# A change to a kernel

A Trainium2 kernel in raw Bass. Each change is traced through the code before it is run; then its result is given, and at the end why.

## The inputs

From the reference program:

~~~python
D_MODEL = 1024
BATCH = 1
SEQ = 1024
DEPTH = 2
DEC_BATCH = 1
DEC_SEQ = 64
PAST_LEN = 2048
CHUNK = 64
N_EVEN = (DEPTH + 1) // 2
N_ODD = DEPTH // 2
HEAD_DIM = 64
Q_BLOCK = 128
LN_EPS = 1e-5
ALPHA = (2 * DEPTH) ** 0.25
BETA = (8 * DEPTH) ** -0.25
D_FF = 4 * D_MODEL
A_HEADS = 8
A_KV_HEADS = 2
A_GROUP = A_HEADS // A_KV_HEADS
WINDOW = 128
WIN_CHUNKS = WINDOW // CHUNK
B_HEADS = 8
B_WIDTH = B_HEADS * HEAD_DIM
W_LORA = 64
A_LORA = 64
G_LORA = 128
B_COLS = 3 * B_WIDTH + W_LORA + A_LORA + G_LORA
RWKV_GN_EPS = 64e-5
C_HEADS = 4
C_VDIM = 2 * HEAD_DIM
C_WIDTH = C_HEADS * C_VDIM
D_HEADS = 8
D_KV_HEADS = 2
D_GROUP = D_HEADS // D_KV_HEADS
IDX_HEADS = 8
IDX_DIM = 64
TOPK_MAX = 256
EVEN_SPLIT = [A_HEADS * HEAD_DIM, A_KV_HEADS * HEAD_DIM, A_KV_HEADS * HEAD_DIM, B_COLS]
COLS_E = sum(EVEN_SPLIT)
COLS_O = sum(ODD_SPLIT)
D_MIX_E = A_HEADS * HEAD_DIM + B_WIDTH
D_MIX_O = C_WIDTH + D_HEADS * HEAD_DIM
kernel_name = 'chunk_streaming_hybrid_encoder_step'
~~~

The reference program's inputs, by name, type and shape:

~~~text
x_prompt: float32 [1, 1024, 1024]
x_sample: float32 [1, 64, 1024]
cache_a_k: float32 [1, 1, 128, 2, 64]
cache_a_v: float32 [1, 1, 128, 2, 64]
state_b_shift: float32 [1, 1, 1, 1792]
state_b_wkv: float32 [1, 1, 8, 64, 64]
cache_c_k: float32 [1, 1, 2048, 4, 2, 64]
cache_c_v: float32 [1, 1, 2048, 4, 128]
cache_d_k: float32 [1, 1, 2048, 2, 64]
cache_d_v: float32 [1, 1, 2048, 2, 64]
cache_d_kidx: float32 [1, 1, 2048, 64]
w_in_even: float32 [1, 1024, 2560]
sink_a: float32 [1, 8]
mu_b: float32 [1, 1792]
w0_b: float32 [1, 512]
w_up_b: float32 [1, 64, 512]
a0_b: float32 [1, 512]
a_up_b: float32 [1, 64, 512]
g_up_b: float32 [1, 128, 512]
k_k_b: float32 [1, 512]
k_a_b: float32 [1, 512]
r_k_b: float32 [1, 8, 64]
lnx_g_b: float32 [1, 512]
lnx_b_b: float32 [1, 512]
w_out_even: float32 [1, 1024, 1024]
w_in_odd: float32 [1, 1024, 2888]
lam_q1_c: float32 [1, 64]
lam_k1_c: float32 [1, 64]
lam_q2_c: float32 [1, 64]
lam_k2_c: float32 [1, 64]
subln_g_c: float32 [1, 128]
w_out_odd: float32 [1, 1024, 1024]
ln_mix_g: float32 [2, 1024]
ln_mix_b: float32 [2, 1024]
ln_ffn_g: float32 [2, 1024]
ln_ffn_b: float32 [2, 1024]
w_ff_up: float32 [2, 1024, 4096]
w_ff_down: float32 [2, 4096, 1024]
~~~

## The kernel

This version passes the check below. Parts that the changes do not touch are left out, as marked.

~~~python
import math
import numpy as np
import concourse.bass as bass
from concourse import mybir
F32 = mybir.dt.float32
F32R = mybir.dt.float32r
F16 = mybir.dt.float16
BF16 = mybir.dt.bfloat16
ALU = mybir.AluOpType
ACT = mybir.ActivationFunctionType
AX = mybir.AxisListType
D = 1024
# ... lines 13 to 45 left out
for _n, _c in (("ident", 128), ("mean", 128), ("heads", 128), ("slopeC", 4), ("slopeD", 8), ("eps", 3),
# ... lines 47 to 52 left out
def constants():
# ... lines 54 to 61 left out
    put("mean", 1.0 / D)
# ... lines 63 to 85 left out
class Steps:
    def __init__(self, nc, name, steps):
        self.sem, self.steps, self.at = nc.alloc_semaphore(name), list(steps), 0
    def step(self, name):
        assert self.steps[self.at % len(self.steps)] == name, (name, self.steps[self.at % len(self.steps)])
        self.at += 1
        return self.sem, 1
    def done(self, t, name):
        return t * len(self.steps) + self.steps.index(name) + 1
    def rounds(self, t):
        return t * len(self.steps)
# ... lines 97 to 126 left out
class Ring:
# ... lines 128 to 141 left out
        arena = self.m.arena
# ... lines 143 to 150 left out
    def split(self, dve, at, fills, u, first):
# ... lines 152 to 158 left out
        nc.vector.tensor_tensor(rounded(m, low), low, rounded(m, high), ALU.subtract).then_inc(self.weights_split, 1)
    def multiply(self, pe, at, u, x_high, x_low, ready=None):
        nc, m = self.m.nc, self.m
        pe.wait_ge(self.weights_split, at + (self.pieces + u + 1))
        low, high = self.low[:, u % SLOTS], self.high[:, u % HIGHS]
        for k in range(8):
            if ready:
                ready(k)
            terms = ((low, x_high), (high, x_low), (high, x_high))
            for n, (w, x) in enumerate(terms):
                for b in range(NB):
                    out = (u % 2) * 2048 + b * 512
                    last = nc.tensor.matmul(
                        m.ps[:, out:out + TB], rounded(m, w)[:, k, :], rounded(m, x(k))[:, b * TB:(b + 1) * TB],
                        start=(k == 0 and n == 0), stop=(k == 7 and n == 2), skip_group_check=True)
        last.then_inc(self.used, 1)
def linear(m, name, tiles, loads, ndma, parts, operand, evacuate, on_vector=False, then=None, norm=None):
    nc = m.nc
    per = 4
    rounds = tiles // per
    ring = m.linears.begin(m.ring, ndma, tiles, tiles)
    high = m.high.rearrange("p (k t) -> p k t", k=8)
    with nc.Block() as block:
        @block.sync
        def _(sp):
            def fill(i, first):
                for u in range(per):
                    ring.load(sp, i * per, u, first, lambda slot: loads(i, u, slot))
# ... lines 187 to 194 stand in the diff
        @block.tensor
        def _(pe):
            if norm:
                norm.tensor(pe)
            def multiply(i, first):
                for u in range(per):
                    if norm and first and u == 1:
                        norm.scales_read(pe)
                    if not first or u >= 2:
                        pe.wait_ge(ring.freed, i * per + (ring.tiles + u - 1))
                    ready = (lambda k: pe.wait_ge(ring.x_split, ring.operands + k + 1)) if first and u == 0 else None
                    ring.multiply(pe, i * per, u, lambda k: high[:, k, :], operand, ready)
            repeat(pe, [(0, 1), (1, rounds)], multiply)
        def leave(engine, i, u):
            engine.wait_ge(ring.used, i * per + (ring.pieces + u + 1))
            evacuate(engine, i * per + u, linear_out(m, u % 2)).then_inc(ring.freed, 1)
            if then:
                engine.wait_ge(ring.freed, i * per + (ring.tiles + u + 1))
                then(i * per + u)
        @block.scalar
        def _(act):
            if norm:
                norm.scalar(act, ring, high)
            else:
                for k in range(8):
                    nc.scalar.activation(rounded(m, high[:, k, :]), operand(k), ACT.Copy).then_inc(ring.x_high, 1)
            if on_vector:
                for u in range(tiles):
                    act.wait_ge(ring.freed, ring.tiles + u + 1)
                    square_tile(m, m.x[:, u, :], u)
            else:
                repeat(act, [(0, 1), (1, rounds)], lambda i, first: [leave(act, i, u) for u in range(per)])
        @block.vector
        def _(dve):
            if norm:
                norm.vector(dve, ring, high, lambda: ring.split(dve, 0, 0, 0, True))
            def body(i, first):
                for u in range(per):
                    if not (norm and first and u == 0):
                        ring.split(dve, i * per, i, u, first)
                    if first and u == 0 and not norm:
                        for k in range(8):
                            dve.wait_ge(ring.x_high, ring.operands + k + 1)
                            nc.vector.tensor_tensor(rounded(m, operand(k)), operand(k), rounded(m, high[:, k, :]),
                                                    ALU.subtract)\
# ... lines 240 to 335 left out
    linear(m, name, 8, loads, 3, [(0, 1), (1, 2)], mixed, add_residual(m), on_vector=True,
           then=lambda tile: sum_tile(m, m.x[:, tile, :], tile))
def mlp(m, layer, norm):
    nc = m.nc
    QUARTERS = FF // D
    up = weight_view(m.io["w_ff_up"][layer])
    down = m.io["w_ff_down"][layer].rearrange("(r p) c -> p r c", p=128)
    w = m.work
    m.acc, high, hidden, hidden_high = (m.arena[:, w + n * 8 * T:w + (n + 1) * 8 * T]
                                        .rearrange("p (k t) -> p k t", k=8) for n in range(4))
    assert w + 32 * T + RING <= m.limit
    ring = m.linears.begin(w + 32 * T, 2, 64, 0)
    relu, added, squared, hidden_rounded, hidden_split, residual = m.mlp_sems
    had = layer * FF // 128
    quarters = [(0, 1), (1, QUARTERS)]
    place_sums(m, high[:, 0:4, :])
    with nc.Block() as block:
        @block.sync
        def _(sp):
            def fill(q, first):
                for u in range(8):
                    ring.load(sp, q * 16, u, first,
                              lambda slot: halves(slot, up[:, :, ds(q * D + 128 * u, 128)]))
                for u in range(8):
                    ring.load(sp, q * 16, 8 + u, first,
                              lambda slot: halves(slot, down[:, ds(q * 8, 8), 128 * u:128 * u + 128]))
# ... lines 362 to 368 stand in the diff
                    .then_inc(residual, 1)
            for u in range(8):
                sum_square(m, u)
        @block.tensor
        def _(pe):
            norm.tensor(pe)
            def multiply(q, first):
                for u in range(8):
                    if first and u == 1:
                        norm.scales_read(pe)
                    if u >= 2:
                        pe.wait_ge(relu, q * 8 + (had + u - 1))
                    elif not first:
                        pe.wait_ge(added, q * 8 + (had + u - 1))
                    ready = (lambda k: pe.wait_ge(ring.x_split, ring.operands + k + 1)) if first and u == 0 else None
                    ring.multiply(pe, q * 16, u, lambda k: high[:, k, :], lambda k: m.x[:, k, :], ready)
                for u in range(8):
                    if u >= 2:
                        pe.wait_ge(added, q * 8 + (had + u - 1))
                    else:
                        pe.wait_ge(relu, q * 8 + (had + 7 + u))
                    ready = (lambda k: pe.wait_ge(hidden_split, q * 8 + (had + k + 1))) if u == 0 else None
                    ring.multiply(pe, q * 16, 8 + u, lambda k: hidden_high[:, k, :], lambda k: hidden[:, k, :], ready)
            repeat(pe, quarters, multiply)
        @block.scalar
        def _(act):
            norm.scalar(act, ring, high)
            def square(q, first):
                for u in range(8):
                    act.wait_ge(ring.used, q * 16 + (ring.pieces + u + 1))
                    nc.scalar.activation(blocks(hidden[:, u, :]), linear_out(m, u % 2), ACT.Relu)\
                        .then_inc(relu, 1)
                    act.wait_ge(relu, q * 8 + (had + u + 1))
                    nc.scalar.activation(hidden[:, u, :], hidden[:, u, :], ACT.Square).then_inc(squared, 1)
            repeat(act, quarters, square)
            for u in range(8):
                act.wait_ge(added, (QUARTERS - 1) * 8 + had + u + 1)
                square_tile(m, m.acc[:, u, :], u)
        @block.vector
        def _(dve):
            def split_hidden(q, u):
# ... lines 410 to 412 left out
                nc.vector.tensor_tensor(rounded(m, hidden[:, u, :]), hidden[:, u, :],
                                        rounded(m, hidden_high[:, u, :]),
                                        ALU.subtract).then_inc(hidden_split, 1)
            def add(q, u):
                dve.wait_ge(ring.used, q * 16 + (ring.pieces + 9 + u))
                acc = blocks(m.acc[:, u, :])
                if isinstance(q, int) and q == 0:
                    dve.wait_ge(residual, layer * 8 + u + 1)
                    nc.vector.scalar_tensor_tensor(out=acc, in0=acc, scalar=ALPHA, in1=linear_out(m, u % 2),
                                                   op0=ALU.mult, op1=ALU.add).then_inc(added, 1)
                else:
                    nc.vector.tensor_tensor(acc, acc, linear_out(m, u % 2), ALU.add).then_inc(added, 1)
                if isinstance(q, int) and q == QUARTERS - 1:
                    dve.wait_ge(added, q * 8 + (had + u + 1))
                    sum_tile(m, m.acc[:, u, :], u)
            def body(q, first):
                for u in range(16):
                    if not (first and u == 0):
                        ring.split(dve, q * 16, q * 4, u, first)
                    if 1 <= u <= 8:
                        split_hidden(q, u - 1)
                    elif u:
                        add(q, u - 9)
                    elif not first:
                        add(q - 1, 7)
            norm.vector(dve, ring, high, lambda: ring.split(dve, 0, 0, 0, True))
# ... lines 439 to 454 stand in the diff
        self.diag = scratch[:, T:T + 1152].rearrange("p (t q) -> p t q", t=9)
        self.small = scratch[:, T + 1152:T + 1188].rearrange("p (v t) -> p v t", v=4)
        self.spots = [(b, o) for b in range(NB) for o in (0, 128, TB - 128)]
        self.sums = bank(m, 3)[:, 0:32].rearrange("p (v t) -> p v t", v=2)
    def tensor(self, pe):
        nc, m = self.m.nc, self.m
        for b in range(NB):
            last = nc.tensor.matmul(m.ps[:, b * 512:b * 512 + TB], m.c("mean"), m.sum[:, b * TB:(b + 1) * TB],
                                    start=True, stop=True)
        last.then_inc(*self.P.step("mean"))
        for v, total in enumerate((m.sum, m.square_sum)):
            for t, (b, o) in enumerate(self.spots):
                at = b * TB + o
                last = nc.tensor.matmul(self.sums[:, v, t:t + 1], total[:, at:at + 128], m.c("mean")[:, 0:1],
                                        start=True, stop=True)
        last.then_inc(*self.P.step("sums"))
        pe.wait_ge(self.V.sem, self.V.done(0, "diag"))
        for t, (b, o) in enumerate(self.spots):
            last = nc.tensor.matmul(m.ps[:, 2048 + b * 512 + o:2048 + b * 512 + o + 128], m.c("mean"),
                                    self.diag[:, t, :], start=True, stop=True)
        last.then_inc(*self.P.step("rstd"))
# ... lines 476 to 487 stand in the diff
        act.wait_ge(self.P.sem, self.P.done(0, "mean"))
        nc.scalar.activation(blocks(self.mean), linear_out(m, 0), ACT.Copy).then_inc(*self.A.step("copy"))
        act.wait_ge(self.P.sem, self.P.done(0, "sums"))
        nc.scalar.activation(self.small[:, 0, :], self.sums[:, 0, 0:9], ACT.Square).then_inc(*self.A.step("square"))
        act.wait_ge(self.V.sem, self.V.done(0, "positive"))
        nc.scalar.activation(self.small[:, 2, :], self.small[:, 1, :], ACT.Sqrt, bias=m.eps(0))\
            .then_inc(*self.A.step("std"))
        for k in range(8):
            act.wait_ge(self.V.sem, self.V.done(0, f"n{k}"))
            nc.scalar.activation(m.x[:, k, :], m.x[:, k, :], ACT.Identity, scale=m.col(self.gain + k),
                                 bias=m.col(self.shift + k)).then_inc(*self.G.step(f"g{k}"))
            if self.split:
                act.wait_ge(self.G.sem, self.G.done(0, f"g{k}"))
                nc.scalar.activation(rounded(m, high[:, k, :]), m.x[:, k, :], ACT.Copy).then_inc(ring.x_high, 1)
    def vector(self, dve, ring=None, high=None, early=None):
        nc, m = self.m.nc, self.m
        tt = nc.vector.tensor_tensor
        def centre(k):
# ... lines 506 to 513 stand in the diff
            dve.wait_ge(ring.x_high, ring.operands + k + 1)
            tt(rounded(m, m.x[:, k, :]), m.x[:, k, :], rounded(m, high[:, k, :]), ALU.subtract)\
                .then_inc(ring.x_split, 1)
        dve.wait_ge(self.A.sem, self.A.done(0, "copy"))
        for k in range(3):
            centre(k)
        dve.wait_ge(self.A.sem, self.A.done(0, "square"))
        tt(self.small[:, 1, :], self.sums[:, 1, 0:9], self.small[:, 0, :], ALU.subtract).then_inc(*self.V.step("var"))
        dve.wait_ge(self.V.sem, self.V.done(0, "var"))
        nc.vector.tensor_scalar(self.small[:, 1, :], self.small[:, 1, :], 0.0, None, ALU.max)\
            .then_inc(*self.V.step("positive"))
        centre(3)
        dve.wait_ge(self.A.sem, self.A.done(0, "std"))
        nc.vector.reciprocal(self.small[:, 3, :], self.small[:, 2, :]).then_inc(*self.V.step("inv"))
        dve.wait_ge(self.V.sem, self.V.done(0, "inv"))
        nc.vector.scalar_tensor_tensor(out=self.diag, in0=m.c("ident").unsqueeze(1).to_broadcast([128, 9, 128]),
                                       scalar=float(D), in1=self.small[:, 3, :].unsqueeze(2).to_broadcast([128, 9, 128]),
# ... lines 531 to 536 stand in the diff
            if self.split and k >= 2:
                low(k - 2)
        if self.split:
            low(6)
            low(7)
def start(m):
    nc, io = m.nc, m.io
    natural = m.arena[:, m.work:m.work + 9 * D].rearrange("p (t d) -> p t d", t=9)
    rows = m.arena[:, m.work + 9 * D:m.work + 9 * D + 128]
    consts = nc.alloc_semaphore("consts_loaded")
    params = nc.alloc_semaphore("params_loaded")
    prompt = nc.alloc_semaphore("prompt_loaded")
    sample = nc.alloc_semaphore("sample_loaded")
    sinks = m.sinks_loaded = nc.alloc_semaphore("sinks_loaded")
    cleared = nc.alloc_semaphore("rows_cleared")
    turned = nc.alloc_semaphore("turned")
    moved = nc.alloc_semaphore("turned_moved")
    by_rows = [("mu", io["mu_b"], 14), ("w0", io["w0_b"], 4), ("a0", io["a0_b"], 4), ("kk", io["k_k_b"], 4),
               ("ka", io["k_a_b"], 4), ("lnxg", io["lnx_g_b"], 4), ("lnxb", io["lnx_b_b"], 4),
               ("subln", io["subln_g_c"], 1)]
    with nc.Block() as block:
        @block.sync
        def _(sp):
            sp.dma_start(m.const, io["consts"][:, 0:m.nconst]).then_inc(consts, 16)
            sp.dma_start(natural[:, 0:8, :], io["x_prompt"][0].rearrange("(t p) d -> p t d", p=128))\
              .then_inc(prompt, 16)
            sp.dma_start(natural[0:TS, 8, :], io["x_sample"][0]).then_inc(sample, 16)
# ... lines 564 to 585 left out
        def _(dve):
            nc.vector.memset(m.om, 0.0)
            nc.vector.memset(rows, 0.0).then_inc(cleared, 1)
            nc.vector.memset(m.x[:, :, TE:T], 0.0)
            for t in range(9):
                n = 128 if t < 8 else TS
                dve.wait_ge(turned, t + 1)
                nc.vector.tensor_copy(m.x[:, :, t * 128:t * 128 + n],
                                      m.ps[:, (t % 2) * 1024:(t % 2) * 1024 + 1024]
                                      .rearrange("p (k t) -> p k t", k=8)[:, :, 0:n]).then_inc(moved, 1)
            dve.wait_ge(turned, 10)
            nc.vector.tensor_copy(m.cols, bank(m, 4)[:, 0:128]).then_inc(moved, 1)
# ... lines 598 to 614 left out
def window_attention(m):
# ... lines 616 to 627 left out
    top, low, total, sink_e, inv = (st[:, 8 * n:8 * n + 8] for n in range(5))
# ... lines 629 to 631 left out
    pre = Steps(nc, "a_pre_pe", [f"v{t}" for t in range(9)] + ["kc", "k7", "k8"])
    prev = Steps(nc, "a_pre_dve", [f"v{t}" for t in range(9)] + ["kc", "k7", "k8"])
    with nc.Block() as block:
        @block.sync
        def _(sp):
            sp.dma_start(kcache, io["cache_a_k"][0, 0].rearrange("s g d -> s (g d)")).then_inc(cached, 16)
            sp.dma_start(vn[:, 9, :], io["cache_a_v"][0, 0].rearrange("s g d -> s (g d)")).then_inc(cached, 16)
            rows = lambda o: o[0, 0].rearrange("s g d -> s (g d)")
            sp.dma_start(rows(io["a_k_s"])[0:64], io["cache_a_k"][0, 0, 64:128].rearrange("s g d -> s (g d)"))\
              .then_inc(stored, 16)
            sp.dma_start(rows(io["a_v_s"])[0:64], io["cache_a_v"][0, 0, 64:128].rearrange("s g d -> s (g d)"))\
              .then_inc(stored, 16)
            sp.wait_ge(prev.sem, prev.done(0, "k8"))
            sp.dma_start(rows(io["a_v_p"]), vn[:, 7, :]).then_inc(stored, 16)
            sp.dma_start(rows(io["a_v_s"])[64:128], vn[0:64, 8, :]).then_inc(stored, 16)
            sp.dma_start(rows(io["a_k_p"]), out_rows[:, 0, :]).then_inc(stored, 16)
            sp.dma_start(rows(io["a_k_s"])[64:128], out_rows[0:64, 1, :]).then_inc(stored, 16)
            sp.wait_ge(stored, 16 * 6)
        @block.gpsimd
        def _(pool):
            nc.gpsimd.memset(qz, 0.0)
            join(m, pool, m.joined)
        @block.tensor
        def _(pe):
            def turn(bk, src, n, name):
                nc.tensor.transpose(bank(m, bk)[0:n, 0:128], src, m.c("ident")).then_inc(*pre.step(name))
            for t in range(9):
                n = 128 if t < 8 else TS
                if t >= 4:
                    pe.wait_ge(prev.sem, prev.done(0, f"v{t - 4}"))
                turn(t % 4, vT[:, t * 128:t * 128 + n], n, f"v{t}")
            pe.wait_ge(cached, 32)
            turn(4, kcache, 128, "kc")
            turn(5, kT[:, TP - 128:TP], 128, "k7")
            turn(6, kT[:, TP:TE], TS, "k8")
        @block.vector
        def _(dve):
            for t in range(9):
                n = 128 if t < 8 else TS
                dve.wait_ge(pre.sem, pre.done(0, f"v{t}"))
                nc.vector.tensor_copy(vn[0:n, t, :], bank(m, t % 4)[0:n, 0:128]).then_inc(*prev.step(f"v{t}"))
            for name, bk, dst in (("kc", 4, kct), ("k7", 5, out_rows[:, 0, :]), ("k8", 6, out_rows[0:64, 1, :])):
                dve.wait_ge(pre.sem, pre.done(0, name))
                n = dst.shape[0]
                nc.vector.tensor_copy(dst, bank(m, bk)[0:n, 0:128]).then_inc(*prev.step(name))
    names = ("a_scores", "a_probs_turned", "a_out", "a_rows_turned", "a_q", "a_probs_moved", "a_rows_moved")
    PS, PT, PO, PU, AQ, AM, AU = (Steps(nc, n, [n]) for n in names)
    VP = Steps(nc, "a_logits", [f"logits{h}" for h in range(4)] + ["max", "top", "low"])
    VN = Steps(nc, "a_norm", ["sum", "inv", "norm"])
    AE = Steps(nc, "a_exps", [f"exp{h}" for h in range(4)] + ["sink"])
# ... lines 682 to 694 left out
    with nc.Block() as block:
        @block.sync
        def _(sp):
            sp.dma_start(io["x_kept"], m.arena[:, m.x_at:m.x_at + 8 * T]).then_inc(kept, 16)
            sp.wait_ge(kept, 16)
# ... lines 700 to 768 left out
        def _(dve):
            def prepare(t, g):
# ... lines 771 to 785 left out
                nc.vector.tensor_tensor(top[:, mine], m.sink[:, mine], low[:, mine], ALU.subtract)
                nc.vector.tensor_scalar(low[:, mine], low[:, mine], -1.0, None, ALU.mult).then_inc(*VP.step("low"))
            def normalise(t, g):
                u, mine = t * 2 + g, slice(4 * g, 4 * g + 4)
                dve.wait_ge(AE.sem, AE.done(u, "sink"))
                nc.vector.tensor_tensor(inv[:, mine], total[:, mine], sink_e[:, mine], ALU.add)\
                    .then_inc(*VN.step("sum"))
                dve.wait_ge(VN.sem, VN.done(u, "sum"))
                nc.vector.reciprocal(inv[:, mine], inv[:, mine]).then_inc(*VN.step("inv"))
                dve.wait_ge(VN.sem, VN.done(u, "inv"))
                ended(dve, PO, u)
                nc.vector.tensor_tensor(
                    on.rearrange("p (a g d) -> p g a d", a=4, g=2)[:, g],
                    bank(m, 6 + g)[:, 0:256].rearrange("p (a d) -> p a d", a=4),
                    inv[:, mine].unsqueeze(2).to_broadcast([128, 4, 64]), ALU.mult).then_inc(*VN.step("norm"))
# ... lines 801 to 839 left out
                    pe.wait_ge(VN.sem, VN.done(t * 2 + (g - 2), "norm"))
# ... lines 841 to 853 left out
                pe.wait_ge(VN.sem, VN.done(t * 2 + 1, "norm"))
# ... lines 855 to 874 left out
def rwkv_prepare(m):
# ... lines 876 to 889 left out
    sg, cum, before, tmp = (m.arena[:, w + n * T:w + n * T + T] for n in range(4))
# ... lines 891 to 896 left out
    S = Steps(nc, "b_shift_dve", ["edge"] + [f"t{j}" for j in range(3 * 14)] + ["last"])
    S2 = nc.alloc_semaphore("b_shift_turned")
    with nc.Block() as block:
        @block.sync
        def _(sp):
            sp.dma_start(wa_up[0:64], io["w_up_b"][0]).then_inc(loaded, 16)
            sp.dma_start(wa_up[64:128], io["a_up_b"][0]).then_inc(loaded, 16)
            sp.dma_start(m.g_up, io["g_up_b"][0]).then_inc(loaded, 16)
            sp.wait_ge(S.sem, S.done(0, "last"))
            for n, out in enumerate(("b_shift_p", "b_shift_s")):
                sp.dma_start(io[out][0, 0, 0].rearrange("(k p) -> k p", p=128), lastr[14 * n:14 * n + 14, :])\
                    .then_inc(stored, 16)
            sp.wait_ge(stored, 32)
        @block.vector
        def _(dve):
# ... lines 912 to 914 left out
            for a, b, at in spots:
                nc.vector.tensor_scalar(edge[:, a:b, 0], p[:, at:at + b - a, 0], -1.0, None, ALU.mult)
                last = nc.vector.tensor_tensor(edge[:, a:b, 1], m.cols[:, ROWS["shift"] + a:ROWS["shift"] + b],
                                               p[:, at:at + b - a, TP], ALU.subtract)
            last.then_inc(*S.step("edge"))
            dve.wait_ge(S.sem, S.done(0, "edge"))
            for j in range(14):
                x = p[:, 4 + j if j < 12 else 6 + j, :]
                d = diff[:, j % 2]
                nc.vector.tensor_tensor(d[:, 1:T], x[:, 0:T - 1], x[:, 1:T], ALU.subtract)\
# ... lines 925 to 933 left out
        def _(pe):
            pe.wait_ge(S.sem, S.done(0, "edge"))
            nc.tensor.transpose(bank(m, 0)[0:28, 0:128], lastc, m.c("ident")).then_inc(S2, 1)
# ... lines 937 to 939 left out
    P = Steps(nc, "b_pe", ["w", "a", "norm", "bonus"])
    V = Steps(nc, "b_dve", ["kk", "kk2", "cum", "before", "ak", "k", "rk", "rkk", "rnorm", "kkn", "bon", "b",
                            "A", "K", "B", "pc"])
    A = Steps(nc, "b_act", ["sg", "a", "norm", "e1", "e2", "e3"])
# ... lines 944 to 947 left out
    with nc.Block() as block:
        @block.tensor
        def _(pe):
            pe.wait_ge(loaded, 48)
            for h in range(4):
# ... lines 953 to 959 left out
                if h:
                    pe.wait_ge(A.sem, A.done(h - 1, "norm"))
# ... lines 962 to 966 left out
                pe.wait_ge(A.sem, A.done(h, "a"))
# ... lines 968 to 972 left out
        def _(act):
            for h in range(4):
# ... lines 975 to 980 left out
                nc.scalar.activation(blocks(sg), linear_out(m, 0), ACT.Sigmoid, bias=m.col(ROWS["w0"] + h))\
                    .then_inc(*A.step("sg"))
                act.wait_ge(P.sem, P.done(h, "a"))
                nc.scalar.activation(blocks(m.a[:, h]), linear_out(m, 1), ACT.Sigmoid,
                                     bias=m.col(ROWS["a0"] + h)).then_inc(*A.step("a"))
                act.wait_ge(P.sem, P.done(h, "norm"))
                nc.scalar.activation(blocks(tmp), linear_out(m, 0), ACT.Sqrt, bias=m.eps(1))\
                    .then_inc(*A.step("norm"))
                act.wait_ge(V.sem, V.done(h, "k"))
                nc.scalar.activation(e1, cum, ACT.Exp, scale=-DECAY).then_inc(*A.step("e1"))
                nc.scalar.activation(e2, e2, ACT.Exp, scale=-DECAY).then_inc(*A.step("e2"))
                nc.scalar.activation(e3, cum, ACT.Exp, scale=DECAY).then_inc(*A.step("e3"))
        @block.vector
        def _(dve):
# ... lines 995 to 999 left out
            for h in range(4):
# ... lines 1001 to 1006 left out
                dve.wait_ge(A.sem, A.done(h, "a"))
# ... lines 1008 to 1010 left out
                tt(e2, cum, sg, ALU.subtract).then_inc(*V.step("before"))
# ... lines 1012 to 1019 left out
                dve.wait_ge(A.sem, A.done(h, "norm"))
# ... lines 1021 to 1028 left out
                dve.wait_ge(A.sem, A.done(h, "e3"))
                after("b")
                tt(r[:, h], r[:, h], e1, ALU.mult)
                tt(kk, kk, e2, ALU.mult).then_inc(*V.step("A"))
# ... lines 1033 to 1036 left out
def rwkv_chunks(m):
    nc, io = m.nc, m.io
    room = {"spare": (m.chunk_at, m.limit), "x": (m.x_at, m.x_at + 8 * T)}
    handed = ("R", "A", "XT1", "LkT", "MbT", "MkT", "Vn", "Bn", "Kn")
# ... lines 1041 to 1049 left out
    S = slot["S"]
    block4 = {n: heads4(a) for n, a in slot.items()}
    p = m.p
    src = {"R": p[:, 4:8, :], "A": m.kk, "B": m.a, "K": p[:, 8:12, :], "V": p[:, 12:16, :]}
    LEVELS = (2, 4, 8, 16, 32)
    pairs = (("L", "A", "B"), ("LT", "B", "A"), ("LkT", "K", "A"), ("MbT", "B", "R"), ("MkT", "K", "R"))
# ... lines 1056 to 1058 left out
    banks.update(U=6, SA=7, S=6, Y=7)
    by_scalar = ("Vn", "Bn", "Kn")
    FP, SP = Steps(nc, "w_free_pe", free_steps), Steps(nc, "w_state_pe", ["U", "SA", "S", "Y"])
    FV = Steps(nc, "w_free_dve", ["L", "X1", "LT", "XT1m", "XT1", "LkT", "MbT", "T2", "MkT",
                                  "X2", "XT2"]
               + sum([[f"T{n}"] + ([f"X{n}"] if n < 32 else []) + [f"XT{n}"] for n in LEVELS[1:]], []))
    SV = Steps(nc, "w_state_dve", ["Sadd", "S"])
    FA = Steps(nc, "w_free_act", ["Vn", "Bn", "Kn"])
    CV, CA = Steps(nc, "w_copies_dve", ["R", "A"]), Steps(nc, "w_copies_act", ["B", "K", "V"])
    SA = Steps(nc, "w_state_act", ["U", "SA", "Y"])
# ... lines 1069 to 1082 left out
    def copies_vector(dve, t, odd, first):
# ... lines 1084 to 1086 left out
        halves_copy(nc.vector.tensor_copy, block4[f"A{odd}"], "A", t).then_inc(*CV.step("A"))
    def copies_scalar(act, t):
        def copy(out, in_):
            return nc.scalar.activation(out, in_, ACT.Copy)
        for name in ("B", "K", "V"):
            halves_copy(copy, block4[name], name, t).then_inc(*CA.step(name))
# ... lines 1093 to 1104 left out
                dve.wait_ge(SP.sem, SP.done(t - 1, "S"))
# ... lines 1106 to 1142 left out
    def chunk_scalar(act, t, odd, free, state, following):
        def copy(out, in_):
            return nc.scalar.activation(out, in_, ACT.Copy)
        def turned(name):
            if free:
                act.wait_ge(FP.sem, FP.done(t, name))
                copy(slot[f"{name}{odd}"], bank(m, banks[name])).then_inc(*FA.step(name))
        def through(name):
            if state:
                act.wait_ge(SP.sem, SP.done(t - 1, name))
                copy(slot[name], bank(m, banks[name])).then_inc(*SA.step(name))
# ... lines 1154 to 1160 left out
        if state:
# ... lines 1162 to 1164 left out
            copy(m.y[0:64, :, cols], y[0:64, :, 0:64])
            copy(m.y[64:128, :, cols], y[64:128, :, 64:128]).then_inc(*SA.step("Y"))
    def chunk_tensor(pe, t, odd, free, state, following):
# ... lines 1168 to 1189 left out
        def through(name):
            if not state:
                return
            if name == "U":
                pe.wait_ge(FV.sem, FV.done(t - 1, "XT32"))
                if not (isinstance(t, int) and t == 1):
                    pe.wait_ge(SV.sem, SV.done(t - 2, "S"))
                    pe.wait_ge(SA.sem, SA.done(t - 2, "Y"))
                product(SP, "U", (f"A{other}", "S"), (f"LkT{other}", f"Vn{other}"))
# ... lines 1199 to 1210 left out
        pe.wait_ge(CV.sem, CV.done(t, "A"))
        pe.wait_ge(CA.sem, CA.done(t, "V"))
# ... lines 1213 to 1219 left out
        for i, n in enumerate(LEVELS):
# ... lines 1221 to 1227 left out
            turned, source, passed = between[n]
            if turned:
                turn(turned, source)
# ... lines 1231 to 1253 left out
        def _(pool):
            for n in ("R0", "A0", "B", "K", "V", "S", "R1", "A1", "state_in"):
                nc.gpsimd.memset(slot[n], 0.0).then_inc(cleared, 1)
        @block.vector
        def _(dve):
            def before(engine):
                dve.wait_ge(cleared, 8)
                copies_vector(dve, 0, 0, True)
            def save(n):
                dve.wait_ge(st_turn, 2 * n + 1)
                nc.vector.tensor_copy(state_out, bank(m, 0)).then_inc(st_move, 1)
            def between(engine):
                save(0)
                dve.wait_ge(st_turn, 2)
                nc.vector.tensor_copy(S, bank(m, 1)).then_inc(st_move, 1)
            over_chunks(dve, chunk_vector, before, between)
            dve.wait_ge(stored, 32 * 4)
            save(1)
        @block.scalar
        def _(act):
            def before(engine):
                act.wait_ge(cleared, 5)
                copies_scalar(act, 0)
            over_chunks(act, chunk_scalar, before, lambda engine: None)
# ... lines 1278 to 1280 left out
                pe.wait_ge(SV.sem, SV.done(t, "S"))
                for h in range(4):
                    last = nc.tensor.transpose(bank(m, 0)[:, h * 128:h * 128 + 128], block4["S"][:, h, :],
                                               m.c("ident"))
# ... lines 1285 to 1297 left out
        def _(sp):
            sp.wait_ge(cleared, 9)
            for h in range(8):
                o = 64 * (h % 2)
                sp.dma_start(heads4(state_in)[o:o + 64, h // 2, o:o + 64], io["state_b_wkv"][0, 0, h])\
                  .then_inc(st_load, 16)
            for n in range(2):
                sp.wait_ge(st_move, 2 * n + 1)
                for h in range(8):
                    o = 64 * (h % 2)
                    sp.dma_start(heads_out[n][h], heads4(state_out)[o:o + 64, h // 2, o:o + 64])\
                      .then_inc(stored, 16)
            sp.wait_ge(stored, 32 * 8)
def rwkv_finish(m):
# ... lines 1312 to 1314 left out
    PM, PG, PV = (Steps(nc, f"e_{n}_made", [n]) for n in ("mean", "gate", "var"))
    VC, VN, VB = Steps(nc, "e_centred", ["centred"]), Steps(nc, "e_normal", ["rstd", "normal"]), \
        Steps(nc, "e_gated", ["bonus", "gated"])
    AS, AD, AF = (Steps(nc, f"e_act_{n}", [n]) for n in ("square", "std", "affine"))
    y = m.y
    back = nc.alloc_semaphore("x_back")
    with nc.Block() as block:
        @block.sync
        def _(sp):
            sp.dma_start(m.arena[:, m.x_at:m.x_at + 8 * T], m.io["x_kept"]).then_inc(back, 16)
            sp.wait_ge(back, 16)
# ... lines 1326 to 1346 left out
        def _(dve):
            for h in range(4):
                dve.wait_ge(PM.sem, PM.done(h, "mean"))
# ... lines 1350 to 1370 left out
        def _(act):
            def square(h):
                act.wait_ge(VC.sem, VC.done(h, "centred"))
                if h >= 2:
                    act.wait_ge(PV.sem, PV.done(h - 2, "var"))
                nc.scalar.activation(sq[:, h % 2], y[:, h], ACT.Square).then_inc(*AS.step("square"))
            def deviation(h):
                act.wait_ge(PV.sem, PV.done(h, "var"))
# ... lines 1379 to 1395 left out
def turn_rows(m):
# ... lines 1397 to 1407 left out
    P = Steps(nc, "r_pe", ["k", "v", "rest"])
    A = Steps(nc, "r_act", ["k"])
    V = Steps(nc, "r_dve", ["v", "rest"])
# ... lines 1411 to 1415 left out
    with nc.Block() as block:
        @block.gpsimd
        def _(pool):
            join(m, pool, m.joined)
        @block.tensor
        def _(pe):
            for t in range(9):
                n, c = n_of(t), slice(t * 128, t * 128 + n_of(t))
                if t >= 2:
                    pe.wait_ge(A.sem, A.done(t - 2, "k"))
# ... lines 1426 to 1440 left out
        def _(act):
            act.wait_ge(lam_p, 2)
            nc.scalar.activation(m.lam[:, 0:2], m.lam[:, 0:2], ACT.Exp).then_inc(lam_e, 1)
            for t in range(9):
                act.wait_ge(P.sem, P.done(t, "k"))
                if t == 0:
                    act.wait_ge(m.joined, 8 + 1)
                if t >= 2:
                    act.wait_ge(stored[t % 2], 16 * 5 * (t // 2))
                nc.scalar.activation(rows[0:n_of(t), t % 2, 0:512], bank(m, 3 * (t % 2))[0:n_of(t), :], ACT.Copy)\
                    .then_inc(*A.step("k"))
        @block.vector
        def _(dve):
# ... lines 1454 to 1458 left out
            nc.vector.tensor_tensor(m.lam[:, 2:3], m.lam[:, 0:1], m.lam[:, 1:2], ALU.subtract).then_inc(lam_p, 1)
# ... lines 1460 to 1478 left out
        def _(sp):
            for t in range(9):
# ... lines 1481 to 1488 left out
                sp.wait_ge(A.sem, A.done(t, "k"))
# ... lines 1490 to 1496 left out
def odd_attention(m):
# ... lines 1498 to 1529 left out
    low, inv, best, lam_rows = small[:, 0:2], small[:, 8:16], small[:, 16:24], small[:, 24:25]
# ... lines 1531 to 1535 left out
    class Family:
        def __init__(self, name, units):
            self.units, self.rounds = units, 0
            self.V = {h: Steps(nc, f"{name}_dve{h}", ["max", "low"]) for h in units}
            self.N = Steps(nc, f"{name}_norm", ["inv", "lam", "part", "norm"])
            self.Q = {h: Steps(nc, f"{name}_q{h}", ["q"]) for h in units}
            self.E = {h: Steps(nc, f"{name}_exp{h}", ["exp"]) for h in units}
            self.P = {h: Steps(nc, f"{name}_scores{h}", ["scores"]) for h in units}
            self.O = {h: Steps(nc, f"{name}_out{h}", ["out"]) for h in units}
    prompt_family, sample_family = Family("o", (0, 1)), Family("os", (0,))
    turned, moved = nc.alloc_semaphore("probs_turned"), nc.alloc_semaphore("probs_moved")
# ... lines 1547 to 1558 left out
        def _(pool):
            for a in (q.rearrange("p h q -> p (h q)"), q_s, qi.rearrange("p h q -> p (h q)"),
                      qi_s.rearrange("p b q -> p (b q)"), on_d):
                nc.gpsimd.memset(a, 0.0)
        @block.sync
        def _(sp):
            c = io["consts"]
            sp.dma_start(probs[:, 0:TP], c[:, CONST["distP"][0]:CONST["distP"][0] + TP]).then_inc(dist_loaded, 16)
            sp.dma_start(both, c[:, CONST["both"][0]:CONST["both"][0] + 128]).then_inc(dist_loaded, 16)
            sp.dma_start(on[:, 0, 0:128], c[:, CONST["corner"][0]:CONST["corner"][0] + 128]).then_inc(dist_loaded, 16)
            sp.wait_ge(free, 1)
            sp.dma_start(probs, c[:, CONST["distS"][0]:CONST["distS"][0] + LS]).then_inc(dist_loaded, 16)
        @block.vector
        def _(dve):
            dve.wait_ge(dist_loaded, 48)
            nc.vector.tensor_copy(corner16, on[:, 0, 0:128])
            nc.vector.tensor_copy(ident16, m.c("ident"))
            nc.vector.tensor_copy(distP, probs[:, 0:TP]).then_inc(free, 1)
            nc.vector.memset(lam_rows[0:64], 1.0)
            nc.vector.tensor_copy(lam_rows[64:128], m.lam[64:128, 3:4])
            wn = m.wn[0:64, 8, :].rearrange("p (b h) -> p h b", h=2)
            nc.vector.tensor_copy(w_s[0:64], wn[:, 0, :])
            nc.vector.tensor_copy(w_s[64:128], wn[:, 1, :])
            dve.wait_ge(dist_loaded, 64)
            nc.vector.tensor_copy(distS, probs).then_inc(free, 1)
# ... lines 1584 to 1596 left out
    def queries(qt, kind):
# ... lines 1598 to 1604 left out
        t.qtile = 0 if kind == "C" else 12
        t.load = t.sample and kind == "C"
# ... lines 1607 to 1625 left out
    def scores(pe, t, i):
# ... lines 1627 to 1637 left out
        keys = kt_s if t.sample else flat(p[:, ds(i + 4, 1), :]) if t.kind == "C" else p[:, 20, :]
# ... lines 1639 to 1672 left out
    def value_group(pe, t, i, h, local, a, z):
        pe.wait_ge(moved, i * t.per + (t.turned + local + 1))
        at, width = (0, 128) if t.sample else (h * 128, 128) if t.kind == "C" else (h * 64, 64)
        for kt in range(a, z):
# ... lines 1677 to 1679 left out
            elif t.kind == "C":
# ... lines 1681 to 1706 left out
    def load_queries(act, t, i, h):
# ... lines 1708 to 1718 left out
        if t.kind == "C":
# ... lines 1720 to 1752 left out
    def normalise(dve, t, i):
# ... lines 1754 to 1761 left out
        nc.vector.reciprocal(inv[:, 0:n], total[:, t.number % 2, ds(i * 2, n)]).then_inc(*N.step("inv"))
        dve.wait_ge(N.sem, N.done(r, "inv"))
        scale = lam_rows if t.sample and t.kind == "C" else m.lam[:, 3:4] if t.kind == "C" else None
        if scale is None:
            nc.vector.memset(small[:, 120:121], 0.0).then_inc(*N.step("lam"))
        else:
            nc.vector.tensor_scalar(inv[:, 2:3], inv[:, n - 1:n], scale, None, ALU.mult).then_inc(*N.step("lam"))
# ... lines 1769 to 1773 left out
        if t.kind == "C" and t.sample:
            nc.vector.memset(small[:, 120:121], 0.0).then_inc(*N.step("part"))
            scaled(dst[:, ds(i * 128, 128)], o[:, 0:128], inv[:, 2:3]).then_inc(*N.step("norm"))
        elif t.kind == "C":
            nc.vector.tensor_scalar(mix, o[:, 0:128], inv[:, 0:1], None, ALU.mult).then_inc(*N.step("part"))
            dve.wait_ge(N.sem, N.done(r, "part"))
            nc.vector.scalar_tensor_tensor(out=dst[:, ds(i * 128, 128)], in0=o[:, 128:256], scalar=inv[:, 2:3],
                                           in1=mix, op0=ALU.mult, op1=ALU.add).then_inc(*N.step("norm"))
        elif t.sample:
            scaled(on_d[0:64, ds(i * 128, 64)], o[0:64, 0:64], inv[0:64, 0:1]).then_inc(*N.step("part"))
            scaled(on_d[64:128, ds(i * 128 + 64, 64)], o[64:128, 64:128], inv[64:128, 0:1]).then_inc(*N.step("norm"))
        else:
            scaled(dst[:, ds(i * 128, 64)], o[:, 0:64], inv[:, 0:1]).then_inc(*N.step("part"))
            scaled(dst[:, ds(i * 128 + 64, 64)], o[:, 64:128], inv[:, 1:2]).then_inc(*N.step("norm"))
# ... lines 1788 to 1814 left out
    def turn_cache_scalar(act, i, at, kind):
# ... lines 1816 to 1819 left out
        if kind == "C":
# ... lines 1821 to 1896 left out
    runs = [(None, [queries(0, "C"), queries(0, "D"), queries(1, "C")])]
    for qt in range(2, NQ + 1):
# ... lines 1899 to 1902 left out
        if qt < NQ:
            run.append(queries(qt, "C"))
# ... lines 1905 to 1907 left out
    sample_c = queries(NQ, "C")
# ... lines 1909 to 1915 left out
        t.done = 0
    for t, run in runs:
        for x in run:
            if x.topk:
                x.done = (x.topk.number * 8 + (4 if x.kind == "C" else 0)) * 2 * EACH
# ... lines 1921 to 1926 left out
    with nc.Block() as block:
# ... lines 1928 to 1943 left out
        def _(act):
            for before, run in runs:
# ... lines 1946 to 1951 left out
                if run[0].load:
                    turn_cache_scalar(act, 0, run[0].turned, "C")
# ... lines 1954 to 1956 left out
                def body(t, i, after):
# ... lines 1958 to 1964 left out
                    if after and after[0].load:
                        act.wait_ge(t.f.P[0].sem, t.f.P[0].rounds(t.round + 1) + i)
                        act.wait_ge(t.f.O[0].sem, t.f.O[0].rounds(t.round + 1) + i)
                        turn_cache_scalar(act, after[1], after[1] * after[0].per + after[0].turned, "C")
# ... lines 1969 to 1996 left out
        def _(sp):
# ... lines 1998 to 2000 left out
            last_c = [t for _, run in runs for t in run if t.kind == "C" and not t.sample][-1]
# ... lines 2002 to 2019 left out
def diff_finish(m):
# ... lines 2021 to 2025 left out
    P, V, A = Steps(nc, "f_pe", ["sum"]), Steps(nc, "f_dve", ["rstd", "normal"]), Steps(nc, "f_act", ["sq", "std"])
    ready = nc.alloc_semaphore("f_ready")
    with nc.Block() as block:
        @block.tensor
        def _(pe):
            pe.wait_ge(ready, 1)
            for h in range(4):
                pe.wait_ge(A.sem, A.done(h, "sq"))
                for b in range(NB):
                    last = nc.tensor.matmul(m.ps[:, b * 512:b * 512 + TB], ones, sq[:, b * TB:(b + 1) * TB],
                                            start=True, stop=True)
                last.then_inc(*P.step("sum"))
        @block.scalar
        def _(act):
            for h in range(4):
                nc.scalar.activation(sq, m.p[:, h, :], ACT.Square).then_inc(*A.step("sq"))
                act.wait_ge(P.sem, P.done(h, "sum"))
                if h:
                    act.wait_ge(V.sem, V.done(h - 1, "normal"))
                nc.scalar.activation(blocks(rstd), linear_out(m, 0), ACT.Sqrt, bias=m.eps(0)).then_inc(*A.step("std"))
        @block.vector
        def _(dve):
            nc.vector.memset(ones, 1.0 / 128)
            nc.vector.tensor_scalar(gain[:, 0:1], m.col(ROWS["subln"]), 1.0 - LAM_INIT, None, ALU.mult)\
                .then_inc(ready, 1)
            dve.wait_ge(ready, 1)
            for h in range(4):
                dve.wait_ge(A.sem, A.done(h, "std"))
                nc.vector.reciprocal(rstd, rstd).then_inc(*V.step("rstd"))
                dve.wait_ge(V.sem, V.done(h, "rstd"))
                nc.vector.scalar_tensor_tensor(out=m.p[:, h, :], in0=m.p[:, h, :], scalar=gain[:, 0:1], in1=rstd,
                                               op0=ALU.mult, op1=ALU.mult).then_inc(*V.step("normal"))
def store(m, norm):
    nc, io = m.nc, m.io
    rows = m.arena[:, m.work:m.work + 2 * D].rearrange("p (s d) -> p s d", s=2)
# ... lines 2061 to 2069 stand in the diff
        @block.tensor
        def _(pe):
            norm.tensor(pe)
            norm.scales_read(pe)
            pe.wait_ge(norm.G.sem, norm.G.done(0, "g7"))
            for t in range(9):
                n = 128 if t < 8 else TS
                if t >= 2:
                    pe.wait_ge(moved, t - 1)
                for k in range(8):
                    at = (t % 2) * 1024 + k * 128
                    last = nc.tensor.transpose(m.ps[0:n, at:at + 128], m.x[:, k, t * 128:t * 128 + n], m.c("ident"))
                last.then_inc(turned, 1)
        @block.vector
        def _(dve):
            norm.vector(dve)
            for t in range(9):
                n = 128 if t < 8 else TS
                dve.wait_ge(turned, t + 1)
                if t >= 2:
                    dve.wait_ge(stored[t % 2], 16 * (t // 2))
                nc.vector.tensor_copy(rows[0:n, t % 2, :], m.ps[0:n, (t % 2) * 1024:(t % 2) * 1024 + 1024])\
                    .then_inc(moved, 1)
        @block.sync
        def _(sp):
            for t in range(9):
                sp.wait_ge(moved, t + 1)
                out = io["y_prompt"][0, t * 128:t * 128 + 128] if t < 8 else io["y_sample"][0]
                sp.dma_start(out, rows[0:128 if t < 8 else TS, t % 2, :]).then_inc(stored[t % 2], 16)
            sp.wait_ge(stored[0], 16 * 5)
            sp.wait_ge(stored[1], 16 * 4)
# ... lines 2101 to 2106 left out
    m.arena = nc.alloc_sbuf_tensor("arena", [128, columns], F32)
# ... lines 2108 to 2152 left out
    norm = Norm(m, "ln1", ROWS["ffng"], ROWS["ffnb"], m.acc)
# ... lines 2154 to 2195 left out
~~~

## The check

Each version is built for the chip and then run in the instruction-level simulator with its race detector on. The run must end, and the outputs must be finite and agree with the reference within bounds. A version can fail by a data race, a semaphore race, a deadlock, NaN or inf, wrong values, a read of memory that it has not written, or a refusal by the build. The simulator fills memory that was never written with NaN and refuses most reads of bytes that still belong to an earlier tile.

## Change 1, to the kernel above

~~~diff
--- before.py
+++ after.py
@@ -187,8 +187,6 @@
             repeat(sp, parts, fill)
         @block.gpsimd
         def _(pool):
-            if norm:
-                norm.gpsimd(pool)
             if on_vector:
                 for u in range(tiles):
                     sum_square(m, u)
@@ -362,7 +360,6 @@
             repeat(sp, quarters, fill)
         @block.gpsimd
         def _(pool):
-            norm.gpsimd(pool)
             for k in range(8):
                 pool.wait_ge(ring.x_split, ring.operands + k + 1)
                 nc.gpsimd.tensor_tensor(m.acc[:, k, :], rounded(m, m.x[:, k, :]), rounded(m, high[:, k, :]), ALU.add)\
@@ -439,16 +436,14 @@
             repeat(dve, [(0, 1), (1, 2), (2, QUARTERS - 1), (QUARTERS - 1, QUARTERS)], body)
             add(QUARTERS - 1, 7)
 class Norm:
-    BY_VECTOR = 4
     def __init__(self, m, name, gain, shift, source=None, split=True):
         nc = m.nc
         self.m, self.gain, self.shift, self.split = m, gain, shift, split
         self.source = m.x if source is None else source
         self.P = Steps(nc, f"{name}_pe", ["mean", "sums", "rstd"])
-        self.V = Steps(nc, f"{name}_dve", ["c0", "c1", "c2", "var", "positive", "c3", "inv", "diag"]
+        self.V = Steps(nc, f"{name}_dve", ["c0", "c1", "c2", "var", "positive", "c3", "inv", "diag", "c4", "c5", "c6", "c7"]
                        + [f"n{k}" for k in range(8)])
         self.A = Steps(nc, f"{name}_act", ["copy", "square", "std"])
-        self.C = Steps(nc, f"{name}_pool", [f"c{k}" for k in range(self.BY_VECTOR, 8)])
         self.G = Steps(nc, f"{name}_affine", [f"g{k}" for k in range(8)])
         scratch = m.arena[:, m.after_x + 16 * T:m.after_x + 16 * T + T + 9 * 128 + 36]
         self.mean = scratch[:, 0:T]
@@ -476,12 +471,6 @@
         pe.wait_ge(self.A.sem, self.A.done(0, "copy"))
     def scales_read(self, pe):
         pe.wait_ge(self.V.sem, self.V.done(0, "n7"))
-    def gpsimd(self, pool):
-        nc, m = self.m.nc, self.m
-        pool.wait_ge(self.A.sem, self.A.done(0, "copy"))
-        for k in range(self.BY_VECTOR, 8):
-            nc.gpsimd.tensor_tensor(m.x[:, k, :], self.source[:, k, :], self.mean, ALU.subtract)\
-                .then_inc(*self.C.step(f"c{k}"))
     def scalar(self, act, ring=None, high=None):
         nc, m = self.m.nc, self.m
         nc.scalar.activation(m.om[:, 6:7], m.eps(0), ACT.Sqrt)
@@ -506,8 +495,6 @@
             tt(m.x[:, k, :], self.source[:, k, :], self.mean, ALU.subtract)\
                 .then_inc(*self.V.step(f"c{k}"))
         def normal(k):
-            if k >= self.BY_VECTOR:
-                dve.wait_ge(self.C.sem, self.C.done(0, f"c{k}"))
             tt(blocks(m.x[:, k, :]), blocks(m.x[:, k, :]), linear_out(m, 1), ALU.mult)\
                 .then_inc(*self.V.step(f"n{k}"))
         def low(k):
@@ -531,6 +518,8 @@
                                        op0=ALU.mult, op1=ALU.mult).then_inc(*self.V.step("diag"))
         if early:
             early()
+        for k in range(4, 8):
+            centre(k)
         dve.wait_ge(self.P.sem, self.P.done(0, "rstd"))
         for k in range(8):
             normal(k)
@@ -2061,9 +2050,6 @@
     turned, moved = nc.alloc_semaphore("y_turned"), nc.alloc_semaphore("y_moved")
     stored = [nc.alloc_semaphore(f"y_stored{s}") for s in range(2)]
     with nc.Block() as block:
-        @block.gpsimd
-        def _(pool):
-            norm.gpsimd(pool)
         @block.scalar
         def _(act):
             norm.scalar(act)
~~~

### Trace

1. Hunks in order.
 - `linear`: the gpsimd block loses `if norm: norm.gpsimd(pool)`; the `on_vector` body stays.
 - `mlp`: the gpsimd block loses `norm.gpsimd(pool)`; the `m.acc` loop gated by `ring.x_split` stays.
 - `Norm.__init__`: `BY_VECTOR` and `self.C` go; `self.V` grows from 16 to 20 names, with c4..c7 after diag.
 - `Norm.gpsimd` goes: it waited for A "copy", then wrote `m.x[:, 4..7, :]`.
 - `normal(k)` loses the wait on `self.C` for k >= 4.
 - `vector` gains `for k in range(4, 8): centre(k)` after `early()` and before the wait on P "rstd".
 - `store`: its gpsimd block goes.

2. Does the order of calls match the names that `Steps.step` asserts? The calls are centre(0..2), "var", "positive", centre(3), "inv", "diag", centre(4..7), then normal(0..7). The list is c0=1, c1=2, c2=3, var=4, positive=5, c3=6, inv=7, diag=8, c4=9, c5=10, c6=11, c7=12, n0=13 up to n7=20. They agree. PE's wait for "diag" is still 8, Scalar's for "positive" still 5, and "n{k}" moves to 13+k through `done`. Nothing printed uses a raw number for V. This closes.

3. Could the move make a cycle? The new centres need only `self.source`, `self.mean` and A "copy", which the engine already waited for before centre(0). PE needs V 8 for "rstd", and all producers of V 1..8 precede the new instructions. Vector then waits for P "rstd", which PE raises without needing c4. `early()` is a weight split placed as before. No cycle.

4. Does any user of the removed `self.C` or `norm.gpsimd` remain? The printed calls were in `linear`, `mlp` and `store`, and all three are deleted. `self.C.sem` was read only in `normal`. Names are clean. In `linear` the `_ (pool)` function still has a body, the `if on_vector` branch.

5. The operands of the new `tt` are SBUF slices of `m.x`, `self.source` and `self.mean`, the same shapes as centre(3). All are legal on VectorE, with two SBUF inputs starting at partition 0. No space is added.

6. In `mlp`, the pool now starts directly with `pool.wait_ge(ring.x_split, ring.operands + k + 1)` and writes `m.acc[:, k, :]`. Could it overwrite or read something still in use by centre(4..7)? `x_split` is raised by low(k), which Vector issues after low's wait on `x_high`. That count comes from Scalar after g{k}, which waited for V 13+k, so c4..c7 (9..12) have finished. Both the write to `m.acc` and the read of `m.x` are ordered behind the centres. This closes.

7. Now the read-after-write inside Vector: centre(k) writes `m.x[:, k, :]` and normal(k) reads and rewrites it. For k = 0..3 what orders them? V counts 1, 2, 3, 6 lie at or below diag = 8; PE issues "rstd" after V >= 8, and Vector waits for P "rstd". That is a completed chain for c0..c3. For k = 4..7 the counts are 9..12, above 8, so "rstd" says nothing about them. Previously `dve.wait_ge(self.C.sem, ...)` covered those four, and it is gone.

8. Is same-engine order enough? The Trainium skill's VectorE page says the DRAIN does not make a same-engine read-after-write safe, and that the compiler treats such a pair as needing a semaphore. It also reports that one intervening Vector op removed the stale read as measured on the chip. That is a measurement of values, not a wait that a race detector can follow. This code itself waits on its own semaphore in such places: `dve.wait_ge(self.V.sem, self.V.done(0, "var"))` between two Vector ops on `small[:, 1, :]`, `"inv"` before diag, and `act.wait_ge(self.G.sem, ...)` before the Copy of `m.x`.

9. Test the split norms (`linear`, `mlp`). The stream is n0, n1, n2, low(0), n3, low(1), n4. low(0) holds `dve.wait_ge(ring.x_high, ring.operands + 1)`. Scalar raises that after G "g0", and g0 waited for V >= 13. V reaches 13 only with all of c4..c7 counted. So Vector has a semaphore chain past c4..c7 before n4: the 12th increment is below 13. n4..n7 are ordered in this case, by low(0)'s wait.

10. Test the norm in `store`. It calls `norm.scalar(act)` and `norm.vector(dve)` with no ring and no high. With `split` true, Scalar would index `high[:, k, :]` on None and low would use `ring.x_high` on None, so this norm must have `split=False`. Then `if self.split and k >= 2` is never taken. Vector's stream after diag is c4, c5, c6, c7, wait P "rstd", n0, n1, n2, n3, n4, n5, n6, n7, with no other wait in between.
 - n4 reads `m.x[:, 4, :]`, written by c4 (V = 9). The last wait observed is P "rstd", carrying V >= 8.
 - n7 reads `m.x[:, 7, :]`, written by c7 (V = 12), with the same gap.
 The distance is seven instructions in each case, but no wait covers it. Does Scalar's g0 help? It waits for V >= 13, but nothing returns from G to Vector before n4. The suspicion stands.

11. The rest of `store`: PE waits for `norm.scales_read` (V = 20) and G "g7" before its transposes, and Scalar's g{k} waits for V 13+k. Cross-engine readers stay ordered. Dropping the gpsimd block takes away no other wait.

12. Weighing. Names, counts, cycles and the split norms hold, the last by low(0)'s `x_high` wait. The one fault is in the final norm: normal(4..7) reads what centre(4..7) wrote on the same engine, with no semaphore reached in between. It does not depend on timing for a detector that wants a wait for each same-engine read-after-write, as the code's own waits suggest. A detector that accepts several intervening Vector instructions would let it through. The forecast is a data race on `m.x[:, 4, :]` in `store`.

Verdict before the run: it fails with a data race (chance of passing: 27 in 100).

### Result

The version failed with a data race.

~~~text
RaceCondition: Single-core race (core 0)
READ(arena) without proper synchronization with prior op WRITE(arena) which is DVE instruction #2768, but this READ is only synchronized with DVE instructions through #2767.
Prior Instruction I-21951 : DVE TensorTensor out=[dt.float32@arena_set+7680:[[53200, 128], [1, 1092]]] in=[dt.float32@arena_set+16416:[[53200, 128], [1, 1092]], dt.float32@arena_set+29520:[[53200, 128], [1, 1092]]] op=AluOpType.subtract  update:S[ln3_dve]++1
Current Instruction I-21960 : DVE TensorTensor out=[dt.float32@arena_set+7680:[[53200, 128], [1, 1092]]] in=[dt.float32@arena_set+7680:[[53200, 128], [1, 1092]], dt.float32@psum_set+2048:[[4096, 128], [512, 3], [1, 364]]] op=AluOpType.mult  update:S[ln3_dve]++1
~~~

## Why change 1 failed

Another version passed the same check. Against the failing version:

~~~diff
--- before.py
+++ after.py
@@ -520,6 +520,7 @@
             early()
         for k in range(4, 8):
             centre(k)
+        dve.wait_ge(self.V.sem, self.V.done(0, "c7"))
         dve.wait_ge(self.P.sem, self.P.done(0, "rstd"))
         for k in range(8):
             normal(k)
~~~

The rule comes from the message: a Vector read counts as ordered behind an earlier Vector write only if a wait or an explicit drain has covered that write. The VectorE page likewise denies that DRAIN makes a same-engine read-after-write safe.

`centre(4)` to `centre(7)` raise `ln3_dve` to 9..12. The next wait, on P "rstd", follows PE's wait for "diag", so it carries only 8. `normal(4)` then reads `m.x[:, 4, :]`.

The offsets fit k=4. The source lies 16416 - 7680 = 8736 = 8·1092 above x, and the mean 29520 - 16416 = 13104 = 12·1092 above that source slice, i.e. 16T above the source base. Write #2768 directly follows #2767, most likely "diag", so no `early()` split stands between. The ids I-21951 to I-21960 leave room for c5..c7, one wait and n0..n3, with no `low`. This is therefore likely the unsplit norm that `store` runs. Before the change, `dve.wait_ge(self.C.sem, ...)` protected these reads.

The added `dve.wait_ge(self.V.sem, self.V.done(0, "c7"))` waits for 12 and is a real completion wait, which cures the missing order. On a chip, the page measured one intervening Vector op as enough; seven stand here, so harm is unlikely and mainly the checker objects (not run).

The trace in hindsight. Steps 7 and 10 decided it: "rstd" covers V only up to 8, and in the unsplit norm no other wait stands before n4. The recount agrees: c4..c7 are 9..12, n0 is 13, and seven Vector instructions separate c4 from n4. Step 9 rightly excuses the split norms, since `low(0)` waits on an increment that follows V 13.

Step 10 inferred `split=False` from the printed calls, as the construction of that norm is left out; the absence of any `low` between the ids, and of an `early()` split between #2767 and #2768, supports it. The result settles the doubt in steps 8 and 12: the detector does not accept seven intervening Vector instructions as order.

To carry over. When work moves from another engine onto the engine that consumes it, and the cross-engine wait is deleted, check that some wait reached before the read carries a count at least as high as the moved writes' increments, separately for each variant of the routine (here split and unsplit).
